# A change to a kernel

A Trainium2 kernel in Tile. Each change is traced through the code before it is run; then its result is given, and at the end why.

## The inputs

From the reference program:

~~~python
D_MODEL = 2048
BATCH = 1
SEQ = 256
DEPTH = 1
N_META = 16
D_MIX = D_MODEL
D_S5 = D_MIX // 2
S5_GROUP = 16
S5_GROUPS = D_S5 // S5_GROUP
S5_STATE = 64
D_ML = D_MIX - D_S5
ML_HEADS = 8
ML_DV = D_ML // ML_HEADS
ML_DK = ML_DV // 2
ML_CHUNK = 64
META_PAD = (-N_META) % ML_CHUNK
QK_CONV = 3
C_QK = 2 * ML_HEADS * ML_DK
C_GATES = 4 * ML_HEADS
D_IN = D_S5 + C_QK + D_ML + D_ML + C_GATES
D_FF = 5632
FFN_CONV = 3
EPS = 1e-6
NEG = -1e30
kernel_name = 'hybrid_s5_mlstm_encoder'
_first_inputs = setup_inputs
_narrow_inputs = setup_inputs
~~~

## The kernel

This version passes the check below. Parts that the changes do not touch are left out, as marked.

~~~python
from contextlib import ExitStack
import numpy as np
import concourse.bass as bass
import concourse.tile as tile
from concourse import mybir
from concourse._compat import with_exitstack
F32 = mybir.dt.float32
F32R = mybir.dt.float32r
AF = mybir.ActivationFunctionType
ALU = mybir.AluOpType
PSUM = bass.MemoryType.PSUM
DRAM = bass.MemoryType.DRAM
P = 128
D = 2048
SEQ = 256
META = 16
L = SEQ + META
KD = D // P
T0 = META - 2
N = L - T0
HEADS = 8
FF = 5632
NF = FF // P
NH = NF // 2
T = 4
C = L // T
NP = 32
EPS = 1e-6
NEG = -1e30
CUTS = [256, 1024]
MAGIC = 12582912.0
# ... lines 32 to 34 left out
PI_CLAMP = 3.1415925
VEC = {}
_o = 0
for _n, _w in (("g_mix", KD), ("g_ffn", KD), ("g_fin", KD), ("cw", 3 * NF), ("cb", NF), ("qw", 24), ("qb", 8),
               ("b_glu", 8), ("g_s5", 8), ("g_head", 8), ("d", 32), ("b_gate", 1)):
    VEC[_n] = (_o, _o + _w)
    _o += _w
NVEC = _o
CST = {}
_o = 0
for _n, _w in (("ident", P), ("mcol", 1), ("gm", 2), ("gs", 2), ("eye", 16), ("em", 72), ("mf", 256), ("mb", N)):
    CST[_n] = (_o, _o + _w)
    _o += _w
NCST = _o
NC0 = CST["mf"][0]
def shape_constants():
# ... lines 51 to 63 left out
    c[i, o + 32 + i // 16] = 1.0
    c[:, CST["mcol"][0]] = np.where(i % 16 == 15, 0.0, NEG)
    o = CST["gm"][0]
    c[i, o + (i // 16) % 2] = 1.0
    o = CST["gs"][0]
    c[i, o + i // 64] = 1.0
    o = CST["eye"][0]
    c[i, o + i % 16] = 1.0
    return c
def prepare(inp):
# ... lines 74 to 77 left out
    vec = np.zeros((P, NVEC), np.float32)
    def put(n, a):
        vec[:, VEC[n][0]:VEC[n][1]] = a
    put("g_mix", col(f("norm_mix_g")[0]))
# ... lines 82 to 88 left out
    put("g_s5", col(f("s5_out_g")[0]))
    put("g_head", f("ml_head_g")[0].T)
    put("d", np.tile(f("s5_d")[0].reshape(32, 32).T, (4, 1)))
    gb = f("ml_gate_b")[0]
# ... lines 93 to 100 left out
    wa = np.concatenate([wg, w[:, :4096]], 1)
    def tiles(a, kb, mb):
        k, m = a.shape
        return np.ascontiguousarray(
            a.reshape(k // (kb * P), kb, P, m // (mb * P), mb, P).transpose(0, 3, 2, 4, 1, 5)
        ).reshape(k // (kb * P) * (m // (mb * P)), P, mb * kb * P)
# ... lines 107 to 110 left out
        "win": tiles(wa, KD, 1),
# ... lines 112 to 117 left out
    G = 64
# ... lines 119 to 127 left out
    b = b.reshape(2, 2, 8, 4, 2, 64, 16)
    bt = b.transpose(2, 4, 6, 3, 1, 0, 5)
    bt = np.broadcast_to(bt[:, None], (8, 4) + bt.shape[1:]).reshape(8, P, 4 * 2 * 2 * 64)
    out["bt"] = bt
    bs = b.transpose(2, 4, 5, 3, 1, 0, 6)
    c = np.stack([f("s5_c_re")[0], f("s5_c_im")[0]]).reshape(2, 2, 8, 4, 2, 16, 64)
    cs = c.transpose(2, 4, 6, 3, 1, 0, 5)
    both = lambda a: np.stack([a, a[:, :, :, :, :, ::-1]], 3)
# ... lines 136 to 140 left out
def body(ctx: ExitStack, tc: tile.TileContext, A: dict, out: bass.AP, dbg: dict = {}):
    nc = tc.nc
    V, S, G = nc.vector, nc.scalar, nc.gpsimd
    def dump(name, ap):
        if name in dbg:
            nc.sync.dma_start(dbg[name], ap)
    def pool(name, side="left", **kw):
        e = ExitStack()
        p = e.enter_context(tc.tile_pool(name=name, bufs=1, side=side, reuse_waits="tile", **kw))
        return e, p
    cp = ctx.enter_context(tc.tile_pool(name="cp", bufs=1, side="left"))
    st = ctx.enter_context(tc.tile_pool(name="st", bufs=1, side="left"))
    ps = ctx.enter_context(tc.tile_pool(name="ps", bufs=1, space=PSUM))
    dr = ctx.enter_context(tc.tile_pool(name="dr", bufs=1, space=DRAM))
    e_lq, lq = pool("lq")
    e_ls, ls = pool("ls")
    e_rx, rx = pool("rx", "right")
    def bank(tag):
        return ps.tile([P, 512], F32, tag=tag, name="ps_" + tag, bufs={"mm": 2, "s5": 3, "ml": 2, "acc": 1}[tag])
    def ring(p, tag, bufs):
        return lambda name, shape=(P, L), dt=F32: p.tile(list(shape), dt, tag=tag, bufs=bufs, name=name)
    l4 = ring(lq, "l4", 8)
    r1m = ring(lq, "r1m", 4)
    r1g = ring(lq, "r1g", 6)
    ST = ls.tile([P, 64, 2, C + 1], F32, name="ST")
    e_li, li = pool("li")
    a4 = ring(li, "a4", 2)
    s2 = ring(li, "s2", 6)
    hp = tc.high_priority
    vec = cp.tile([P, NVEC], F32, name="vec")
    cst = cp.tile([P, NC0], F32, name="cst")
    ones = cp.tile([P, P], F32, name="ones")
    er = cp.tile([P, 80], F32, name="er")
    epsc = cp.tile([P, 1], F32, name="epsc")
    hpi = cp.tile([P, 1], F32, name="hpi")
# ... lines 176 to 179 left out
    G.memset(hpi, float(np.pi / 2))
    def vc(n, i=0):
        o = VEC[n][0] + i
        return vec[:, o:o + 1]
    def kc(n):
        return cst[:, CST[n][0]:CST[n][1]]
    ident = kc("ident")
    last_raw = [None]
    def stream(src, n):
        pieces = []
        with hp():
            for j in range(0, n, 8):
                pieces.append(piece(src[:, j * P:j * P + min(8, n - j) * P], [min(8, n - j) * P]))
        return getter(pieces)
    def piece(src, cuts):
        raw = st.tile([P, 1024], F32, tag="raw", bufs=3, name="raw")
        hi = st.tile([P, 1024], F32R, tag="hi", bufs=3, name="hi")
        lo = st.tile([P, 1024], F32R, tag="lo", bufs=3, name="lo")
        a = 0
        for b in cuts:
            last_raw[0] = nc.sync.dma_start(raw[:, a:b], src[:, a:b])
            S.activation(hi[:, a:b], raw[:, a:b], AF.Copy)
            V.tensor_tensor(out=lo[:, a:b], in0=raw[:, a:b], in1=hi.bitcast(F32)[:, a:b], op=ALU.subtract)
            a = b
        return hi, lo
    def getter(pieces):
        def get(i):
            h, l = pieces[i // 8]
            s = slice((i % 8) * P, (i % 8) * P + P)
            return h[:, s], l[:, s]
        return get
    def mm3(out_ap, get, rhs, n, w0=0, first=True, last=True):
        for i in range(n):
            h, l = get(w0 + i)
            xh, xl = rhs(i)
            nc.tensor.matmul(out_ap, h, xh, start=(first and i == 0), stop=False)
            nc.tensor.matmul(out_ap, h, xl, start=False, stop=False)
            nc.tensor.matmul(out_ap, l, xh, start=False, stop=(last and i == n - 1))
    def mm2(bank_, get, hilo, n, cols):
        both = bank_.rearrange("p (j t) -> p j t", j=2)
        for i in range(n):
            h, l = get(i)
            x = hilo(i)
            nc.tensor.matmul(both[:, :, :cols], h, x, start=(i == 0), stop=False)
            nc.tensor.matmul(both[:, 1, :cols], l, x[:, 0, :], start=False, stop=(i == n - 1))
        return both[:, 0, :cols], both[:, 1, :cols]
    def behind(a, b):
        tc.add_manual_dep(a.ins, b.ins.name, mybir.DependencyInfo(
            mybir.DependencyClass.NoSync, mybir.DependencyReason.DATA), reason="order")
    def split(hi, lo, src, g):
        S.activation(hi, src, AF.Copy, scale=g)
        V.scalar_tensor_tensor(out=lo, in0=src, scalar=g, in1=hi.bitcast(F32), op0=ALU.mult, op1=ALU.subtract)
    def rstd(dst, acc, scale, rows=P):
        S.activation(dst, acc, AF.Sqrt, scale=scale, bias=epsc[:rows])
        V.reciprocal(out=dst, in_=dst)
    Xh = rx.tile([P, KD, L], F32R, name="Xh")
    Xl = rx.tile([P, KD, L], F32R, name="Xl")
    R = cp.tile([P, L], F32, name="R")
    par = a4("par", [P, 3, P])
    xcs = []
    def x_load(q, a=0, b=4):
        if a == 0:
            xcs.append(l4("xc", [P, 4, L]))
        return nc.sync.dma_start(xcs[q][:, a:b], A["xt"][:, 4 * q + a:4 * q + b, :])
    def x_split(q, a=0, b=4):
        for j in range(a, b):
            k = 4 * q + j
            split(Xh[:, k, :], Xl[:, k, :], xcs[q][:, j, :], vc("g_mix", k))
# ... lines 248 to 261 left out
        get0 = getter(pieces)
# ... lines 263 to 267 left out
    behind(nc.sync.dma_start(cst, A["cst"][:, :NC0]), xd)
    STf = ST.rearrange("p a r c -> p (a r c)")
    bts = [STf[:, 4416 + 1024 * i:5440 + 1024 * i] for i in range(4)]
    def X(t0, t1):
        return lambda i: (Xh[:, i, t0:t1], Xl[:, i, t0:t1])
    def win_block(b, t0=0):
        get = get0 if b == 0 else stream(A["win"][b], KD)
        p = bank("mm")
        mm3(p[:, :L - t0], get, X(t0, L), KD)
        return p
    pg = win_block(0)
    gsb = r1g("gsb")
# ... lines 280 to 286 left out
    G.tensor_tensor(out=gsb, in0=gsb, in1=R, op=ALU.mult)
    dump("R", R)
    def s5_tables():
        def pair(name):
            t = l4(name, [P, 2, 2, P])
            return t[:, 0], t[:, 1]
# ... lines 293 to 303 left out
        ang, n_ = w1[:, 0, :], w1[:, 1, :]
        S.activation(dt, ldt, AF.Exp)
        V.tensor_scalar(out=are, in0=are, scalar1=-1e-4, scalar2=0.0, op0=ALU.min, op1=ALU.add)
        V.tensor_tensor(out=mag, in0=are, in1=dt, op=ALU.mult)
        V.tensor_tensor(out=ang, in0=aim, in1=dt, op=ALU.mult)
        S.activation(mag, mag, AF.Exp)
        V.tensor_scalar(out=n_, in0=ang, scalar1=float(1.0 / (2.0 * np.pi)), scalar2=MAGIC, op0=ALU.mult, op1=ALU.add)
        V.tensor_scalar(out=n_, in0=n_, scalar1=MAGIC, scalar2=0.0, op0=ALU.subtract, op1=ALU.add)
        for c in (TWO_PI_1, TWO_PI_2, TWO_PI_3):
            V.scalar_tensor_tensor(out=ang, in0=n_, scalar=-c, in1=ang, op0=ALU.mult, op1=ALU.add)
        V.tensor_scalar(out=ang, in0=ang, scalar1=PI_CLAMP, scalar2=-PI_CLAMP, op0=ALU.min, op1=ALU.max)
        sn, cs = w2[:, 0, :], w2[:, 1, :]
        S.activation(cs, ang, AF.Abs)
        S.activation(cs, cs, AF.Sin, scale=-1.0, bias=hpi)
        S.activation(sn, ang, AF.Sin)
        G.tensor_tensor(out=l1[:, 0, :], in0=mag, in1=cs, op=ALU.mult)
        G.tensor_tensor(out=l1[:, 1, :], in0=mag, in1=sn, op=ALU.mult)
        a1, a2 = w3[:, 0, :], w3[:, 1, :]
        den, p_ = w1[:, 0, :], w1[:, 1, :]
        G.tensor_tensor(out=a1, in0=are, in1=are, op=ALU.mult)
        G.tensor_tensor(out=a2, in0=aim, in1=aim, op=ALU.mult)
        G.tensor_tensor(out=den, in0=a1, in1=a2, op=ALU.add)
        V.reciprocal(out=den, in_=den)
        V.tensor_scalar(out=p_, in0=l1[:, 0, :], scalar1=-1.0, scalar2=0.0, op0=ALU.add, op1=ALU.add)
        G.tensor_tensor(out=a1, in0=p_, in1=are, op=ALU.mult)
        G.tensor_tensor(out=a2, in0=l1[:, 1, :], in1=aim, op=ALU.mult)
        G.tensor_tensor(out=a1, in0=a1, in1=a2, op=ALU.add)
        G.tensor_tensor(out=z[:, 0, :], in0=a1, in1=den, op=ALU.mult)
        G.tensor_tensor(out=a1, in0=l1[:, 1, :], in1=are, op=ALU.mult)
        G.tensor_tensor(out=a2, in0=p_, in1=aim, op=ALU.mult)
        G.tensor_tensor(out=a1, in0=a1, in1=a2, op=ALU.subtract)
        G.tensor_tensor(out=z[:, 1, :], in0=a1, in1=den, op=ALU.mult)
        def cmul(o, a, b, c0, c1):
            s = slice(c0, c1)
            G.tensor_tensor(out=w0[:, :, s], in0=a[:, :, s], in1=b[:, :, s], op=ALU.mult)
            G.tensor_tensor(out=w1[:, :, s], in0=a[:, :, s], in1=b[:, ::-1, s], op=ALU.mult)
            G.tensor_tensor(out=o[:, 0, s], in0=w0[:, 0, s], in1=w0[:, 1, s], op=ALU.subtract)
            G.tensor_tensor(out=o[:, 1, s], in0=w1[:, 0, s], in1=w1[:, 1, s], op=ALU.add)
# ... lines 342 to 350 left out
        td = dr.tile([4, 2, NP, 2, 2, 64], F32, name="td")
        for k in range(1, 5):
            for d in range(2):
                s = 4 - k if d == 0 else k - 1
                for g in range(2):
                    r0 = 64 * g + 32 * d
                    nc.sync.dma_start(
                        td[s, g, :, d].rearrange("j r p -> j (r p)"),
                        tkc[k - 1][r0:r0 + 32].rearrange("a r p -> a (r p)"))
        cmul(lam[2], l1, l1, 0, 64)
        cmul(lam[3], lam[2], l1, 0, 64)
# ... lines 362 to 366 left out
        for nm, src in ((4, lam[4]), (8, l8), (12, l12), (16, l16)):
            a = cp.tile([P, 64], F32, name=f"l{nm}r")
            b = cp.tile([P, 64, 2], F32, name=f"l{nm}i")
# ... lines 370 to 373 left out
        la = cp.tile([P, 64, 2, 4], F32, name="la")
        lb = cp.tile([P, 64, 2, 4], F32, name="lb")
# ... lines 376 to 391 left out
        za = cp.tile([P, 64, 2], F32, name="za")
        zb = cp.tile([P, 64, 2], F32, name="zb")
# ... lines 394 to 401 left out
    tb = s5_tables()
# ... lines 403 to 410 left out
    U = lq.tile([P, NP, C], F32, name="U")
    G.memset(ST[:, 0:32, :, 0:1], 0.0)
    ud = dr.tile([4, 2, P, T, C], F32, name="ud")
    un2 = ring(lq, "un2", 2)
    unp = {}
    def u_block(m):
        p = win_block(1 + m)
        if m % 2 == 0:
            unp[0] = un2("un", [P, 2, T, C])
        un = unp[0]
        with hp():
            uo = un[:, m % 2].rearrange("p s c -> p c s")
            src = p[:, :L].rearrange("p (c s) -> p c s", s=T)
            if m == 0:
                S.copy(uo, src)
                src = uo
            V.tensor_tensor(out=uo, in0=src, in1=R.rearrange("p (c s) -> p c s", s=T), op=ALU.mult)
        if m % 2 == 0:
            return
        b = m // 2
        nc.sync.dma_start(ud[b].rearrange("m p s c -> p m (s c)"), un.rearrange("p m s c -> p m (s c)"))
        for s in range(T):
            nc.sync.dma_start(U[32 * s:32 * s + 32, 8 * b:8 * b + 8, :],
                              ud[b, :, :, s, :].rearrange("m (q g) c -> g (m q) c", q=4))
    def in_coefs(hb, tb):
        t = s2("tcf", [P, 4, 2, 64])
        if hb < 8:
            b = bts[hb // 2][:, (hb % 2) * 512:(hb % 2) * 512 + 512].rearrange("p (q r k) -> p q r k", q=4, r=2)
        else:
            b = s2("bcf", [P, 4, 2, 64])
        nc.sync.dma_start(t.rearrange("p q r k -> p (q r k)"),
                          tb["td"][:, :, 2 * hb:2 * hb + 2].rearrange("s g j d r p -> (s g) (j d r p)")
                          .unsqueeze(1).to_broadcast([8, 16, 512]))
        if hb >= 8:
            nc.sync.dma_start(b.rearrange("p q r k -> p (q r k)"), A["bt"][hb // 2, :, (hb % 2) * 512:(hb % 2) * 512 + 512])
        pp = l4("pp", [P, 2, 4, 2, 64])
        p1, p2 = pp[:, 0], pp[:, 1]
        V.tensor_tensor(out=p1, in0=t, in1=b, op=ALU.mult)
        G.tensor_tensor(out=p2, in0=t, in1=b[:, :, ::-1, :], op=ALU.mult)
        V.tensor_tensor(out=p1[:, :, 0, :], in0=p1[:, :, 0, :], in1=p1[:, :, 1, :], op=ALU.subtract)
        G.tensor_tensor(out=p1[:, :, 1, :], in0=p2[:, :, 0, :], in1=p2[:, :, 1, :], op=ALU.add)
        ic = a4("ic", [P, 8, 2, 64])
        gm = kc("gm")
        pf = p1.rearrange("p q r k -> p (q r) k")
        S.activation(ic[:, :, 0, :], pf, AF.Copy, scale=gm[:, 0:1])
        V.tensor_scalar(out=ic[:, :, 1, :], in0=pf, scalar1=gm[:, 1:2], scalar2=0.0, op0=ALU.mult, op1=ALU.add)
        return ic.rearrange("p (q d r) g k -> p q d r (g k)", q=2, d=2)
    def in_proj(hb, ic):
        for q in range(2):
            j = 2 * hb + q
            p = bank("s5")
            pv = p[:, :4 * C].rearrange("p (d r c) -> p d r c", d=2, r=2)
            for d in range(2):
                rhs = U[:, j, :] if d == 0 else U[:, j, ::-1]
                for ri in range(2):
                    nc.tensor.matmul(pv[:, d, ri, :], ic[:, q, d, ri, :], rhs, start=True, stop=True)
            S.copy(ST[:, 2 * j:2 * j + 2, :, 1:], pv)
    n4 = C // 4
    def cstep(lr, li, h, dst, src, n, last):
        t1 = l4("t1", [P, 32, 2, n4])[:, :, :, :n]
        t2 = l4("t2", [P, 32, 2, n4])[:, :, :, :n]
        sl = slice(32 * h, 32 * h + 32)
        V.tensor_tensor(out=t1, in0=src, in1=lr[:, sl].unsqueeze(2).unsqueeze(3).to_broadcast([P, 32, 2, n]), op=ALU.mult)
        G.tensor_tensor(out=t2, in0=src[:, :, ::-1, :], in1=li[:, sl, :].unsqueeze(3).to_broadcast([P, 32, 2, n]), op=ALU.mult)
        V.tensor_tensor(out=dst, in0=dst, in1=t1, op=ALU.add)
        last.tensor_tensor(out=dst, in0=dst, in1=t2, op=ALU.add)
    def sv(h, j, a0, a1):
        return ST[:, 32 * h:32 * h + 32, :, 1 + j + 4 * a0:1 + j + 4 * (a1 - 1) + 1:4]
    def rec_local(tb, h):
        for j in range(1, 4):
            cstep(*tb[4], h, sv(h, j, 0, n4), sv(h, j - 1, 0, n4), n4, V)
    def rec_carry(tb):
        lr, li = tb[16]
        for a in range(1, n4):
            t1 = cp.tile([P, 64, 2], F32, tag="q1", bufs=2, name="q1")
            t2 = cp.tile([P, 64, 2], F32, tag="q2", bufs=2, name="q2")
            src = ST[:, :, :, 4 * a]
            dst = ST[:, :, :, 4 * a + 4]
            G.tensor_tensor(out=t1, in0=src, in1=lr.unsqueeze(2).to_broadcast([P, 64, 2]), op=ALU.mult)
            G.tensor_tensor(out=t2, in0=src[:, :, ::-1], in1=li, op=ALU.mult)
            G.tensor_tensor(out=t1, in0=t1, in1=t2, op=ALU.add)
            G.tensor_tensor(out=dst, in0=dst, in1=t1, op=ALU.add)
    def rec_spread(tb, h):
        for j in range(3):
            cstep(*tb[4 * j + 4], h, sv(h, j, 1, n4), sv(h, 3, 0, n4 - 1), n4 - 1, G)
    rows = {}
    def gate_rows():
        S.activation(gsb, gsb, AF.Identity, bias=vc("b_gate"))
        x = gsb[64:104, :]
        e = r1g("ge")[:40]
        lf = r1g("glf")[:40]
        c = r1g("gc")
        M = r1g("gM")
        em = lq.tile([P, L], F32, name="em")
        G.memset(c, 0.0)
        S.activation(e, x, AF.Abs)
        S.activation(e, e, AF.Exp, scale=-1.0)
        S.activation(e, e, AF.Ln, bias=1.0)
        V.tensor_scalar(out=lf, in0=x, scalar1=0.0, scalar2=0.0, op0=ALU.min, op1=ALU.add)
        V.tensor_tensor(out=lf, in0=lf, in1=e, op=ALU.subtract)
        F = r1g("gF")[:40]
        o1 = ones[:40, 0:1].to_broadcast([40, L])
        G.memset(F, 0.0)
        G.memset(M, 0.0)
        V.tensor_tensor_scan(out=F[0:8], data0=o1[0:8], data1=lf[0:8], initial=0.0, op0=ALU.mult, op1=ALU.add)
        V.tensor_tensor_scan(out=F[32:40, ::-1], data0=o1[32:40], data1=lf[32:40, ::-1], initial=0.0, op0=ALU.mult, op1=ALU.add)
        V.tensor_tensor(out=c[0:40], in0=gsb[0:40], in1=F, op=ALU.subtract)
        V.tensor_tensor_scan(out=M[0:8], data0=o1[0:8], data1=c[0:8], initial=NEG, op0=ALU.mult, op1=ALU.max)
        V.tensor_tensor_scan(out=M[32:40, ::-1], data0=o1[32:40], data1=c[32:40, ::-1], initial=NEG, op0=ALU.mult, op1=ALU.max)
        V.tensor_tensor(out=em[:40], in0=F, in1=M[:40], op=ALU.add)
        S.activation(em[:40], em[:40], AF.Exp, scale=-1.0)
        S.mul(M, M, -1.0)
        nmd = dr.tile([40, L], F32, name="nmd")
        nmm = dr.tile([2, 8, 16, L], F32, name="nmm")
        nc.sync.dma_start(nmd, M[:40])
        for d in range(2):
            nc.sync.dma_start(nmm[d], M[32 * d:32 * d + 8].unsqueeze(1).to_broadcast([8, 16, L]))
        cT = lq.tile([P, 2, 40], F32, name="cT")
        for i in range(2):
            pc = bank("ml")
            nc.tensor.matmul(pc[:, :40], c[:, META + 128 * i:META + 128 * i + 128], ident[:, :40], start=True, stop=True)
            S.copy(cT[:, i, :], pc[:, :40])
        cmd = dr.tile([2, 8, 16], F32, name="cmd")
        cM = lq.tile([P, 2], F32, name="cM")
        for d in range(2):
            nc.sync.dma_start(cmd[d], c[32 * d:32 * d + 8, 0:16])
            nc.sync.dma_start(cM[:, d:d + 1], cmd[d].rearrange("h (s o) -> (h s) o", o=1))
        V.tensor_tensor(out=cM[:, 1:2], in0=cM[:, 1:2], in1=kc("mcol"), op=ALU.add)
        rows.update(em=em, nmd=nmd, nmm=nmm, cT=cT, cM=cM)
        dump("em", em[:40])
        dump("cT", cT)
    def qk_block(m):
        t0 = T0 if m < 4 else 0
# ... lines 544 to 561 left out
    vm = lq.tile([P, 8, META], F32, name="vm")
    vmt = lq.tile([P, P], F32, name="vmt")
# ... lines 564 to 584 left out
    def o_block(h):
        p = win_block(25 + h, T0)
        o = osb[h // 4][:, h % 4, :]
        with hp():
            V.tensor_tensor(out=o, in0=p[:, :N], in1=R[:, T0:], op=ALU.mult)
    def o_gates():
        for o in osb:
            S.activation(o, o, AF.Sigmoid)
    ml = {}
    er_ = lambda r: er[:, 40 - r:80 - r]
    def ml_meta():
# ... lines 596 to 604 left out
        nb2 = lq.tile([P, 2], F32, name="nb2")
# ... lines 606 to 611 left out
        V.scalar_tensor_tensor(out=pm[:, 1:N], in0=sm[:, 1:N], scalar=0.125, in1=pm[:, 1:N], op0=ALU.mult, op1=ALU.mult)
        V.scalar_tensor_tensor(out=pm[:, N + 1:N + 2], in0=sm[:, 1:2], scalar=0.125, in1=pm[:, N + 1:N + 2], op0=ALU.mult, op1=ALU.mult)
# ... lines 614 to 616 left out
        em = kc("em")
# ... lines 618 to 629 left out
        G.tensor_tensor(out=mk[:, :256], in0=nb[:, 0, 2:], in1=kh("mf"), op=ALU.add)
        G.tensor_tensor(out=mk[:, 256:], in0=nb[:, 1, :], in1=kh("mb"), op=ALU.add)
# ... lines 632 to 648 left out
        G.tensor_tensor(out=sm[:, 0:128], in0=af[:, 128:], in1=bf, op=ALU.add)
        G.tensor_tensor(out=sm[:, 128:], in0=ab, in1=bb[:, 0:130], op=ALU.add)
# ... lines 651 to 667 left out
    def ml_norm():
        rec = r1g("rec", [P, N])[:40]
        S.activation(rec, ml["den"][:40, :N], AF.Abs)
        V.tensor_tensor(out=rec, in0=rec, in1=rows["em"][:40, T0:], op=ALU.max)
        V.reciprocal(out=rec, in_=rec)
        rd = dr.tile([40, N], F32, name="rd")
# ... lines 674 to 688 left out
        rsd = dr.tile([8, N], F32, name="rsd")
# ... lines 690 to 704 left out
    yd = dr.tile([4, 2, 2, T, 16, 4, C], F32, name="yd")
    ysp = {}
    ed = cp.tile([P, 32, 16], F32, name="ed")[:32]
    G.tensor_tensor(out=ed, in0=kc("eye")[:32].unsqueeze(1).to_broadcast([32, 32, 16]),
                    in1=vec[:32, VEC["d"][0]:VEC["d"][1]].unsqueeze(2).to_broadcast([32, 32, 16]), op=ALU.mult)
    def s5_coefs(m, tb):
        gs = kc("gs")
        kp = bank("s5")
        po = bank("s5")
        mo0 = [None, None]
        mkp = None
        for i in range(2):
# ... lines 717 to 720 left out
            zz = zr("zz", [P, 2, 8, 16])
            z1, z2 = zz[:, 0], zz[:, 1]
            zx = zr("zx", [P, 8, 2, 16])
            flat = lambda a: a[:, d0:d0 + 4].rearrange("p d r -> p (d r)").unsqueeze(2).to_broadcast([P, 8, 16])
            cb = lambda a, sw: bc[:, a, sw].rearrange("p d r h -> p (d r) h")
            G.tensor_tensor(out=z1, in0=cb(1, 0), in1=flat(tb["za"]), op=ALU.mult)
            G.tensor_tensor(out=z2, in0=cb(1, 1), in1=flat(tb["zb"]), op=ALU.mult)
            G.tensor_tensor(out=z1, in0=z1, in1=z2, op=ALU.add)
            for g in range(2):
                S.activation(zx[:, :, g, :], z1, AF.Copy, scale=gs[:, g:g + 1])
            c1 = c1r("c1", [P, 8, 4, 16])
            c2 = c2r("c2", [P, 8, 4, 16])
            lam = lambda t: t[:, d0:d0 + 4].rearrange("p d r k -> p (d r) k").unsqueeze(3).to_broadcast([P, 8, 4, 16])
# ... lines 734 to 737 left out
            for q in range(2):
                qq = 2 * i + q
                j = 4 * m + qq
                for n_, (dd, ri) in enumerate(((1, 0), (1, 1), (0, 0), (0, 1))):
                    c0 = 0 if dd == 1 else 48
                    w = (2 * q + dd) * 2 + ri
                    mk_ = nc.tensor.matmul(
                        kp[:32, 112 * qq + c0:112 * qq + c0 + 64],
                        zx[:, w].rearrange("p g h -> p (g h)"),
                        c1[:, w].rearrange("p k h -> p (k h)"),
                        start=(n_ == 0), stop=(n_ == 3), skip_group_check=True)
                    if mkp is not None:
                        behind(mk_, mkp)
                    mkp = mk_
# ... lines 752 to 764 left out
        k4 = kp[:32, :448].rearrange("p (q k h) -> p q k h", q=4, k=7)
        V.tensor_tensor(out=k4[:, :, 3, :], in0=k4[:, :, 3, :], in1=ed[:, 4 * m:4 * m + 4, :], op=ALU.add)
        gx = gxr("gx", [P, 4, 2, 7, 16])[:32]
        gm = kc("gm")
        S.activation(gx[:, :, 0], k4, AF.Copy, scale=gm[:32, 0:1])
        V.tensor_scalar(out=gx[:, :, 1], in0=k4, scalar1=gm[:32, 1:2], scalar2=0.0, op0=ALU.mult, op1=ALU.add)
        m0 = m0r("m0", [P, 4, P])
        for s in range(T):
            nc.sync.dma_start(m0[32 * s:32 * s + 32].rearrange("p q (g c) -> p (q g) c", g=2),
                              gx[:, :, :, 3 - s:7 - s].rearrange("p q g k h -> p (q g) (k h)"))
        return po, m0
    def s5_out(m, po, m0):
        for q in range(4):
            nc.tensor.matmul(po[:, q * C:q * C + C], m0[:, q, :], U[:, 4 * m + q, :], start=False, stop=(q == 3),
                             skip_group_check=True)
        if m % 2 == 0:
            ysp[0] = un2("ysc", [P, 2, 4 * C])
        ysc = ysp[0]
        S.copy(ysc[:, m % 2], po[:, :4 * C])
        if m % 2 == 0:
            return
        b = m // 2
        for g in range(2):
            nc.sync.dma_start(yd[b, g].rearrange("m t h q c -> (t h) m (q c)"), ysc[64 * g:64 * g + 64])
        for q in range(4):
            for g in range(2):
                r0 = 32 * q + 16 * g
                nc.sync.dma_start(U[r0:r0 + 16, 8 * b:8 * b + 8, :], yd[b, g, :, :, :, q, :].rearrange("m t h c -> h (m t) c"))
    def s5_gelu(m):
        if m == 0:
            s5["yg"] = l2b.tile([P, 2, 8, L], F32R, name="yg")
        yg = s5["yg"]
        g = U[:, 4 * m:4 * m + 4, :].rearrange("p t c -> p (t c)")
        S.activation(g, g, AF.Gelu_apprx_tanh)
        S.copy(yg[:, 0, m, :], g)
        V.tensor_tensor(out=yg[:, 1, m, :], in0=g, in1=yg[:, 0, m, :].bitcast(F32), op=ALU.subtract)
    def s5_glu():
        yg = s5["yg"]
        y5 = l2a.tile([P, 2, 8, L], F32R, name="y5")
        acc = r1g("s5acc")
        for b in range(4):
            get = stream(A["wglu"][b], 16)
            for i in range(2):
                m = 2 * b + i
                p = bank("mm")
                mm3(p[:, :L], get, lambda k: (yg[:, 0, k, :], yg[:, 1, k, :]), 8, 8 * i)
                sg = r1m("sg")
                with hp():
                    S.activation(sg, p[:, :L], AF.Sigmoid, bias=vc("b_glu", m))
                V.tensor_tensor(out=sg, in0=sg, in1=U[:, 4 * m:4 * m + 4, :].rearrange("p t c -> p (t c)"), op=ALU.mult)
                tok = lambda j: y5[:, j, m, :].rearrange("p (c s) -> p s c", s=T)
                split(tok(0), tok(1), sg.rearrange("p (s c) -> p s c", s=T), vc("g_s5", m))
                sq = acc if m == 0 else r1m("sq5")
                S.activation(sq, sg, AF.Square)
                if m:
                    G.tensor_tensor(out=acc, in0=acc, in1=sq, op=ALU.add)
        pa = bank("s5")
        nc.tensor.matmul(pa[:, :L], ones, acc, start=True, stop=True)
        R5 = r1g("R5")
        rstd(R5.rearrange("p (c s) -> p s c", s=T), pa[:, :L].rearrange("p (s c) -> p s c", s=T), 1.0 / 1024)
        s5.update(y5=y5, R5=R5)
        dump("y5", y5.bitcast(F32))
    def s5_in(m):
        for hb in (2 * m, 2 * m + 1):
            in_proj(hb, in_coefs(hb, tb))
# ... lines 830 to 849 left out
    zr = ring(lo_, "z", 4)
    gxr = ring(lo_, "gx", 2)
    m0r = ring(lq, "m0", 2)
# ... lines 853 to 875 left out
    h1 = rh.tile([P, KD, N], F32, name="h1")
# ... lines 877 to 881 left out
    ch = hs.tile([P, NCST - NC0], F32, name="ch")
    nc.sync.dma_start(ch, A["cst"][:, NC0:])
    def kh(n):
        return ch[:, CST[n][0] - NC0:CST[n][1] - NC0]
# ... lines 886 to 891 left out
    y5, R5 = s5["y5"], s5["R5"]
    for m in range(8):
        get = stream(A["wout"][8 + m], 16)
# ... lines 895 to 909 left out
    e_rh2, rh2 = pool("rh2", "right")
    X2t = rh2.tile([P, KD, 2, N], F32R, name="X2")
    X2h, X2l = X2t[:, :, 0, :], X2t[:, :, 1, :]
    acc2 = rh2.tile([P, N], F32, name="acc2")
    for m in range(8):
        get = stream(A["wout"][m], 16)
# ... lines 916 to 929 left out
    e_fp, fp = pool("fp")
    f1 = lambda name, n=N: fp.tile([P, n], F32, tag="f1", bufs=8, name=name)
    pa = bank("acc")
    X2 = lambda t0: (lambda i: (X2h[:, i, t0:], X2l[:, i, t0:]))
    accf = fp.tile([P, SEQ], F32, name="accf")
    R2 = fp.tile([P, N], F32, name="R2")
    for hf in range(2):
        a2 = fp.tile([P, NH, 2, SEQ], F32R, tag="a2", bufs=1, name="a2")
        for fi in range(NH):
# ... lines 939 to 956 left out
            mm2(p, get, lambda i: X2t[:, i, :, 2:], KD, SEQ)
            u = fp.tile([P, 2, SEQ], F32, tag="u2", bufs=2, name="u2")
            V.tensor_tensor(out=u, in0=p.rearrange("p (j t) -> p j t", j=2), in1=t.unsqueeze(1).to_broadcast([P, 2, SEQ]), op=ALU.mult)
            G.tensor_tensor(out=t, in0=u[:, 0, :], in1=u[:, 1, :], op=ALU.add)
            S.copy(a2[:, fi, 0, :], t)
            V.tensor_tensor(out=a2[:, fi, 1, :], in0=t, in1=a2[:, fi, 0, :].bitcast(F32), op=ALU.subtract)
        for m in range(KD):
            p = bank("mm")
            get = stream(A["wd"][hf * KD + m], NH)
            hm = h1[:, m, 2:]
            for part in mm2(p, get, lambda k: a2[:, k], NH, SEQ):
                V.tensor_tensor(out=hm, in0=hm, in1=part, op=ALU.add)
# ... lines 969 to 976 left out
    pa = bank("acc")
# ... lines 978 to 997 left out
def kernel(**inputs):
    import concourse.bacc as _bacc
    from concourse.bass_utils import run_bass_kernel_spmd as _run
    arrays = prepare(inputs)
    nc = _bacc.Bacc("TRN2", target_bir_lowering=False, num_devices=1)
    aps = {n: nc.dram_tensor(n, a.shape, mybir.dt.from_np(a.dtype), kind="ExternalInput").ap() for n, a in arrays.items()}
    o = nc.dram_tensor("out", (D, SEQ), F32, kind="ExternalOutput").ap()
    with tile.TileContext(nc, schedule_with_timeline_sim=True) as tc:
        body(tc, aps, o)
    r = _run(nc, [arrays], core_ids=[0])
    return np.ascontiguousarray(r.results[0]["out"].T)[None]
~~~

## The check

Each version is built for the chip and then run in the instruction-level simulator with its race detector on. The run must end, and the outputs must be finite and agree with the reference within bounds. A version can fail by a data race, a semaphore race, a deadlock, NaN or inf, wrong values, a read of memory that it has not written, or a refusal by the build. The simulator fills memory that was never written with NaN and refuses most reads of bytes that still belong to an earlier tile. Tile gives a tile its slot at its first write; tiles of one tag take their slots in the order in which the code first writes them, while other ready work may be reordered; a deadlock over slots is found when the kernel is built.

## Change 1, to the kernel above

~~~diff
--- before.py
+++ after.py
@@ -24,6 +24,8 @@
 NH = NF // 2
 T = 4
 C = L // T
+A17 = C // 4
+UW = C + 2 * (A17 - 1)
 NP = 32
 EPS = 1e-6
 NEG = -1e30
@@ -42,7 +44,7 @@
 NVEC = _o
 CST = {}
 _o = 0
-for _n, _w in (("ident", P), ("mcol", 1), ("gm", 2), ("gs", 2), ("eye", 16), ("em", 72), ("mf", 256), ("mb", N)):
+for _n, _w in (("ident", P), ("mcol", 1), ("eye", 16), ("em", 72), ("mf", 256), ("mb", N)):
     CST[_n] = (_o, _o + _w)
     _o += _w
 NCST = _o
@@ -63,10 +65,6 @@
     o = CST["em"][0]
     c[i, o + 32 + i // 16] = 1.0
     c[:, CST["mcol"][0]] = np.where(i % 16 == 15, 0.0, NEG)
-    o = CST["gm"][0]
-    c[i, o + (i // 16) % 2] = 1.0
-    o = CST["gs"][0]
-    c[i, o + i // 64] = 1.0
     o = CST["eye"][0]
     c[i, o + i % 16] = 1.0
     return c
@@ -88,7 +86,9 @@
     put("b_glu", col(f("s5_b_glu")[0]))
     put("g_s5", col(f("s5_out_g")[0]))
     put("g_head", f("ml_head_g")[0].T)
-    put("d", np.tile(f("s5_d")[0].reshape(32, 32).T, (4, 1)))
+    dk = np.zeros((4, 32, 32), np.float32)
+    dk[:2, :16] = f("s5_d")[0].reshape(32, 2, 16).transpose(1, 2, 0)
+    put("d", dk.reshape(P, 32))
     gb = f("ml_gate_b")[0]
     place = {0: 0, 2: 32, 1: 64, 3: 96}
     o = VEC["b_gate"][0]
@@ -127,7 +127,7 @@
     b = np.stack([f("s5_b_re")[0], f("s5_b_im")[0]])
     b = b.reshape(2, 2, 8, 4, 2, 64, 16)
     bt = b.transpose(2, 4, 6, 3, 1, 0, 5)
-    bt = np.broadcast_to(bt[:, None], (8, 4) + bt.shape[1:]).reshape(8, P, 4 * 2 * 2 * 64)
+    bt = np.broadcast_to(bt[:, :, :, None], bt.shape[:3] + (4,) + bt.shape[3:]).reshape(8, P, 4 * 2 * 2 * 64)
     out["bt"] = bt
     bs = b.transpose(2, 4, 5, 3, 1, 0, 6)
     c = np.stack([f("s5_c_re")[0], f("s5_c_im")[0]]).reshape(2, 2, 8, 4, 2, 16, 64)
@@ -162,10 +162,10 @@
     l4 = ring(lq, "l4", 8)
     r1m = ring(lq, "r1m", 4)
     r1g = ring(lq, "r1g", 6)
-    ST = ls.tile([P, 64, 2, C + 1], F32, name="ST")
+    ST = ls.tile([P, 64, 2, C], F32, name="ST")
     e_li, li = pool("li")
     a4 = ring(li, "a4", 2)
-    s2 = ring(li, "s2", 6)
+    s2 = ring(li, "s2", 5)
     hp = tc.high_priority
     vec = cp.tile([P, NVEC], F32, name="vec")
     cst = cp.tile([P, NC0], F32, name="cst")
@@ -215,14 +215,6 @@
             nc.tensor.matmul(out_ap, h, xh, start=(first and i == 0), stop=False)
             nc.tensor.matmul(out_ap, h, xl, start=False, stop=False)
             nc.tensor.matmul(out_ap, l, xh, start=False, stop=(last and i == n - 1))
-    def mm2(bank_, get, hilo, n, cols):
-        both = bank_.rearrange("p (j t) -> p j t", j=2)
-        for i in range(n):
-            h, l = get(i)
-            x = hilo(i)
-            nc.tensor.matmul(both[:, :, :cols], h, x, start=(i == 0), stop=False)
-            nc.tensor.matmul(both[:, 1, :cols], l, x[:, 0, :], start=False, stop=(i == n - 1))
-        return both[:, 0, :cols], both[:, 1, :cols]
     def behind(a, b):
         tc.add_manual_dep(a.ins, b.ins.name, mybir.DependencyInfo(
             mybir.DependencyClass.NoSync, mybir.DependencyReason.DATA), reason="order")
@@ -267,7 +259,7 @@
         behind(nc.sync.dma_start(par, A["par"]), xd)
     behind(nc.sync.dma_start(cst, A["cst"][:, :NC0]), xd)
     STf = ST.rearrange("p a r c -> p (a r c)")
-    bts = [STf[:, 4416 + 1024 * i:5440 + 1024 * i] for i in range(4)]
+    bts = [STf[:, 64 * C + 1024 * i:64 * C + 1024 * i + 1024] for i in range(4)]
     def X(t0, t1):
         return lambda i: (Xh[:, i, t0:t1], Xl[:, i, t0:t1])
     def win_block(b, t0=0):
@@ -348,14 +340,14 @@
             c = r1g(f"tkc{i}", [P, 2, 64])
             S.copy(c, t[:, :, 64:128])
             tkc.append(c)
-        td = dr.tile([4, 2, NP, 2, 2, 64], F32, name="td")
+        td = dr.tile([2, 4, NP, 2, 2, 64], F32, name="td")
         for k in range(1, 5):
             for d in range(2):
                 s = 4 - k if d == 0 else k - 1
                 for g in range(2):
                     r0 = 64 * g + 32 * d
                     nc.sync.dma_start(
-                        td[s, g, :, d].rearrange("j r p -> j (r p)"),
+                        td[g, s, :, d].rearrange("j r p -> j (r p)"),
                         tkc[k - 1][r0:r0 + 32].rearrange("a r p -> a (r p)"))
         cmul(lam[2], l1, l1, 0, 64)
         cmul(lam[3], lam[2], l1, 0, 64)
@@ -408,91 +400,95 @@
         G.memset(o[:, 0, 0:1], 0.0)
     G.memset(kE[64:128], 0.0)
     G.memset(kO[0:64], 0.0)
-    U = lq.tile([P, NP, C], F32, name="U")
+    U = lq.tile([P, NP, UW], F32, name="U")
+    U0 = A17 - 1
     G.memset(ST[:, 0:32, :, 0:1], 0.0)
-    ud = dr.tile([4, 2, P, T, C], F32, name="ud")
-    un2 = ring(lq, "un2", 2)
+    ud = dr.tile([4, 2, P, T, UW], F32, name="ud")
+    un2 = ring(li, "un2", 2)
+    ysr = ring(lq, "ysc", 2)
     unp = {}
     def u_block(m):
         p = win_block(1 + m)
         if m % 2 == 0:
-            unp[0] = un2("un", [P, 2, T, C])
+            unp[0] = un2("un", [P, 2, T, UW])
         un = unp[0]
         with hp():
-            uo = un[:, m % 2].rearrange("p s c -> p c s")
-            src = p[:, :L].rearrange("p (c s) -> p c s", s=T)
+            uo = un[:, m % 2, :, U0:U0 + C].rearrange("p s (j a) -> p a j s", j=4)
+            src = p[:, :L].rearrange("p (a j s) -> p a j s", s=T, j=4)
             if m == 0:
                 S.copy(uo, src)
                 src = uo
-            V.tensor_tensor(out=uo, in0=src, in1=R.rearrange("p (c s) -> p c s", s=T), op=ALU.mult)
+            V.tensor_tensor(out=uo, in0=src, in1=R.rearrange("p (a j s) -> p a j s", s=T, j=4), op=ALU.mult)
         if m % 2 == 0:
             return
         b = m // 2
+        with hp():
+            for mm in range(2):
+                S.copy(un[:, mm, :, 0:U0], un[:, mm, :, U0 + 3 * A17:U0 + 4 * A17 - 1])
+                S.copy(un[:, mm, :, U0 + C:], un[:, mm, :, U0 + 1:U0 + A17])
         nc.sync.dma_start(ud[b].rearrange("m p s c -> p m (s c)"), un.rearrange("p m s c -> p m (s c)"))
-        for s in range(T):
-            nc.sync.dma_start(U[32 * s:32 * s + 32, 8 * b:8 * b + 8, :],
-                              ud[b, :, :, s, :].rearrange("m (q g) c -> g (m q) c", q=4))
+        nc.sync.dma_start(U[:, 8 * b:8 * b + 8, :], ud[b].rearrange("m (q x) s c -> (x s) (m q) c", q=4))
     def in_coefs(hb, tb):
         t = s2("tcf", [P, 4, 2, 64])
         if hb < 8:
             b = bts[hb // 2][:, (hb % 2) * 512:(hb % 2) * 512 + 512].rearrange("p (q r k) -> p q r k", q=4, r=2)
         else:
             b = s2("bcf", [P, 4, 2, 64])
-        nc.sync.dma_start(t.rearrange("p q r k -> p (q r k)"),
-                          tb["td"][:, :, 2 * hb:2 * hb + 2].rearrange("s g j d r p -> (s g) (j d r p)")
-                          .unsqueeze(1).to_broadcast([8, 16, 512]))
+        for g in range(2):
+            nc.sync.dma_start(t[64 * g:64 * g + 64].rearrange("p q r k -> p (q r k)"),
+                              tb["td"][g, :, 2 * hb:2 * hb + 2].rearrange("s j d r p -> s (j d r p)")
+                              .unsqueeze(0).to_broadcast([16, 4, 512]))
         if hb >= 8:
             nc.sync.dma_start(b.rearrange("p q r k -> p (q r k)"), A["bt"][hb // 2, :, (hb % 2) * 512:(hb % 2) * 512 + 512])
-        pp = l4("pp", [P, 2, 4, 2, 64])
-        p1, p2 = pp[:, 0], pp[:, 1]
+        p1 = a4("ic", [P, 4, 2, 64])
+        p2 = l4("pp", [P, 4, 2, 64])
         V.tensor_tensor(out=p1, in0=t, in1=b, op=ALU.mult)
         G.tensor_tensor(out=p2, in0=t, in1=b[:, :, ::-1, :], op=ALU.mult)
         V.tensor_tensor(out=p1[:, :, 0, :], in0=p1[:, :, 0, :], in1=p1[:, :, 1, :], op=ALU.subtract)
         G.tensor_tensor(out=p1[:, :, 1, :], in0=p2[:, :, 0, :], in1=p2[:, :, 1, :], op=ALU.add)
-        ic = a4("ic", [P, 8, 2, 64])
-        gm = kc("gm")
-        pf = p1.rearrange("p q r k -> p (q r) k")
-        S.activation(ic[:, :, 0, :], pf, AF.Copy, scale=gm[:, 0:1])
-        V.tensor_scalar(out=ic[:, :, 1, :], in0=pf, scalar1=gm[:, 1:2], scalar2=0.0, op0=ALU.mult, op1=ALU.add)
-        return ic.rearrange("p (q d r) g k -> p q d r (g k)", q=2, d=2)
+        return p1.rearrange("p (q d) r k -> p q d r k", q=2)
     def in_proj(hb, ic):
         for q in range(2):
             j = 2 * hb + q
             p = bank("s5")
-            pv = p[:, :4 * C].rearrange("p (d r c) -> p d r c", d=2, r=2)
+            pv = p[:, :4 * C - 4].rearrange("p (d r c) -> p d r c", d=2, r=2)
             for d in range(2):
-                rhs = U[:, j, :] if d == 0 else U[:, j, ::-1]
+                uj = U[:, j, 0:C - 1] if d == 0 else U[:, j, UW - C + 1:][:, ::-1]
                 for ri in range(2):
-                    nc.tensor.matmul(pv[:, d, ri, :], ic[:, q, d, ri, :], rhs, start=True, stop=True)
+                    for g in range(2):
+                        gg = slice(64 * g, 64 * g + 64)
+                        nc.tensor.matmul(pv[gg, d, ri, :], ic[gg, q, d, ri, :], uj[gg], start=True, stop=True)
             S.copy(ST[:, 2 * j:2 * j + 2, :, 1:], pv)
-    n4 = C // 4
     def cstep(lr, li, h, dst, src, n, last):
-        t1 = l4("t1", [P, 32, 2, n4])[:, :, :, :n]
-        t2 = l4("t2", [P, 32, 2, n4])[:, :, :, :n]
+        t1 = l4("t1", [P, 32, 2, n])
+        t2 = l4("t2", [P, 32, 2, n])
         sl = slice(32 * h, 32 * h + 32)
         V.tensor_tensor(out=t1, in0=src, in1=lr[:, sl].unsqueeze(2).unsqueeze(3).to_broadcast([P, 32, 2, n]), op=ALU.mult)
         G.tensor_tensor(out=t2, in0=src[:, :, ::-1, :], in1=li[:, sl, :].unsqueeze(3).to_broadcast([P, 32, 2, n]), op=ALU.mult)
         V.tensor_tensor(out=dst, in0=dst, in1=t1, op=ALU.add)
         last.tensor_tensor(out=dst, in0=dst, in1=t2, op=ALU.add)
     def sv(h, j, a0, a1):
-        return ST[:, 32 * h:32 * h + 32, :, 1 + j + 4 * a0:1 + j + 4 * (a1 - 1) + 1:4]
+        o = (A17 * (j + 1)) if j < 3 else 1
+        return ST[:, 32 * h:32 * h + 32, :, o + a0:o + a1]
     def rec_local(tb, h):
         for j in range(1, 4):
-            cstep(*tb[4], h, sv(h, j, 0, n4), sv(h, j - 1, 0, n4), n4, V)
+            n = A17 - j // 3
+            cstep(*tb[4], h, sv(h, j, 0, n), sv(h, j - 1, 0, n), n, V)
     def rec_carry(tb):
         lr, li = tb[16]
-        for a in range(1, n4):
+        for a in range(1, A17 - 1):
             t1 = cp.tile([P, 64, 2], F32, tag="q1", bufs=2, name="q1")
             t2 = cp.tile([P, 64, 2], F32, tag="q2", bufs=2, name="q2")
-            src = ST[:, :, :, 4 * a]
-            dst = ST[:, :, :, 4 * a + 4]
-            G.tensor_tensor(out=t1, in0=src, in1=lr.unsqueeze(2).to_broadcast([P, 64, 2]), op=ALU.mult)
-            G.tensor_tensor(out=t2, in0=src[:, :, ::-1], in1=li, op=ALU.mult)
-            G.tensor_tensor(out=t1, in0=t1, in1=t2, op=ALU.add)
-            G.tensor_tensor(out=dst, in0=dst, in1=t1, op=ALU.add)
+            src = ST[:, :, :, a]
+            dst = ST[:, :, :, a + 1]
+            with hp():
+                V.tensor_tensor(out=t1, in0=src, in1=lr.unsqueeze(2).to_broadcast([P, 64, 2]), op=ALU.mult)
+                V.tensor_tensor(out=t2, in0=src[:, :, ::-1], in1=li, op=ALU.mult)
+                V.tensor_tensor(out=dst, in0=dst, in1=t1, op=ALU.add)
+                V.tensor_tensor(out=dst, in0=dst, in1=t2, op=ALU.add)
     def rec_spread(tb, h):
         for j in range(3):
-            cstep(*tb[4 * j + 4], h, sv(h, j, 1, n4), sv(h, 3, 0, n4 - 1), n4 - 1, G)
+            cstep(*tb[4 * j + 4], h, sv(h, j, 1, A17), sv(h, 3, 0, A17 - 1), A17 - 1, G)
     rows = {}
     def gate_rows():
         S.activation(gsb, gsb, AF.Identity, bias=vc("b_gate"))
@@ -704,11 +700,10 @@
     s5 = {}
     yd = dr.tile([4, 2, 2, T, 16, 4, C], F32, name="yd")
     ysp = {}
-    ed = cp.tile([P, 32, 16], F32, name="ed")[:32]
-    G.tensor_tensor(out=ed, in0=kc("eye")[:32].unsqueeze(1).to_broadcast([32, 32, 16]),
-                    in1=vec[:32, VEC["d"][0]:VEC["d"][1]].unsqueeze(2).to_broadcast([32, 32, 16]), op=ALU.mult)
+    ed = cp.tile([P, 32, 16], F32, name="ed")[:64]
+    G.tensor_tensor(out=ed, in0=kc("eye")[:64].unsqueeze(1).to_broadcast([64, 32, 16]),
+                    in1=vec[:64, VEC["d"][0]:VEC["d"][1]].unsqueeze(2).to_broadcast([64, 32, 16]), op=ALU.mult)
     def s5_coefs(m, tb):
-        gs = kc("gs")
         kp = bank("s5")
         po = bank("s5")
         mo0 = [None, None]
@@ -720,14 +715,12 @@
             nc.sync.dma_start(bc.rearrange("p a b c d e -> p (a b c d e)"), A["bcs"][hb])
             zz = zr("zz", [P, 2, 8, 16])
             z1, z2 = zz[:, 0], zz[:, 1]
-            zx = zr("zx", [P, 8, 2, 16])
             flat = lambda a: a[:, d0:d0 + 4].rearrange("p d r -> p (d r)").unsqueeze(2).to_broadcast([P, 8, 16])
             cb = lambda a, sw: bc[:, a, sw].rearrange("p d r h -> p (d r) h")
             G.tensor_tensor(out=z1, in0=cb(1, 0), in1=flat(tb["za"]), op=ALU.mult)
             G.tensor_tensor(out=z2, in0=cb(1, 1), in1=flat(tb["zb"]), op=ALU.mult)
             G.tensor_tensor(out=z1, in0=z1, in1=z2, op=ALU.add)
-            for g in range(2):
-                S.activation(zx[:, :, g, :], z1, AF.Copy, scale=gs[:, g:g + 1])
+            zf = zz.rearrange("p a w h -> p (a w h)")
             c1 = c1r("c1", [P, 8, 4, 16])
             c2 = c2r("c2", [P, 8, 4, 16])
             lam = lambda t: t[:, d0:d0 + 4].rearrange("p d r k -> p (d r) k").unsqueeze(3).to_broadcast([P, 8, 4, 16])
@@ -741,14 +734,16 @@
                 for n_, (dd, ri) in enumerate(((1, 0), (1, 1), (0, 0), (0, 1))):
                     c0 = 0 if dd == 1 else 48
                     w = (2 * q + dd) * 2 + ri
-                    mk_ = nc.tensor.matmul(
-                        kp[:32, 112 * qq + c0:112 * qq + c0 + 64],
-                        zx[:, w].rearrange("p g h -> p (g h)"),
-                        c1[:, w].rearrange("p k h -> p (k h)"),
-                        start=(n_ == 0), stop=(n_ == 3), skip_group_check=True)
-                    if mkp is not None:
-                        behind(mk_, mkp)
-                    mkp = mk_
+                    for g in range(2):
+                        gg = slice(64 * g, 64 * g + 64)
+                        mk_ = nc.tensor.matmul(
+                            kp[32 * g:32 * g + 32, 112 * qq + c0:112 * qq + c0 + 64],
+                            zf[gg, 16 * w:16 * w + 32],
+                            c1[gg, w].rearrange("p k h -> p (k h)"),
+                            start=(n_ == 0), stop=(n_ == 3), skip_group_check=True)
+                        if mkp is not None:
+                            behind(mk_, mkp)
+                        mkp = mk_
                 for dd in range(2):
                     for ri in range(2):
                         x = ST[:, 2 * j + dd, ri, 0:C]
@@ -762,23 +757,24 @@
                                 mo0[g] = mo
                             else:
                                 behind(mo, mo0[g])
-        k4 = kp[:32, :448].rearrange("p (q k h) -> p q k h", q=4, k=7)
+        k4 = kp[:64, :448].rearrange("p (q k h) -> p q k h", q=4, k=7)
         V.tensor_tensor(out=k4[:, :, 3, :], in0=k4[:, :, 3, :], in1=ed[:, 4 * m:4 * m + 4, :], op=ALU.add)
-        gx = gxr("gx", [P, 4, 2, 7, 16])[:32]
-        gm = kc("gm")
-        S.activation(gx[:, :, 0], k4, AF.Copy, scale=gm[:32, 0:1])
-        V.tensor_scalar(out=gx[:, :, 1], in0=k4, scalar1=gm[:32, 1:2], scalar2=0.0, op0=ALU.mult, op1=ALU.add)
-        m0 = m0r("m0", [P, 4, P])
+        gx = gxr("gx", [P, 4, 7, 16])[:64]
+        S.copy(gx, k4)
+        m0 = m0r("m0", [P, 4, 64])
         for s in range(T):
-            nc.sync.dma_start(m0[32 * s:32 * s + 32].rearrange("p q (g c) -> p (q g) c", g=2),
-                              gx[:, :, :, 3 - s:7 - s].rearrange("p q g k h -> p (q g) (k h)"))
+            for g in range(2):
+                nc.sync.dma_start(m0[64 * g + s:64 * g + 64:T],
+                                  gx[32 * g:32 * g + 16, :, 3 - s:7 - s].rearrange("p q k h -> p q (k h)"))
         return po, m0
     def s5_out(m, po, m0):
         for q in range(4):
-            nc.tensor.matmul(po[:, q * C:q * C + C], m0[:, q, :], U[:, 4 * m + q, :], start=False, stop=(q == 3),
-                             skip_group_check=True)
+            for g in range(2):
+                gg = slice(64 * g, 64 * g + 64)
+                nc.tensor.matmul(po[gg, q * C:q * C + C], m0[gg, q, :], U[gg, 4 * m + q, U0:U0 + C], start=False,
+                                 stop=(q == 3), skip_group_check=True)
         if m % 2 == 0:
-            ysp[0] = un2("ysc", [P, 2, 4 * C])
+            ysp[0] = ysr("ysc", [P, 2, 4 * C])
         ysc = ysp[0]
         S.copy(ysc[:, m % 2], po[:, :4 * C])
         if m % 2 == 0:
@@ -789,15 +785,16 @@
         for q in range(4):
             for g in range(2):
                 r0 = 32 * q + 16 * g
-                nc.sync.dma_start(U[r0:r0 + 16, 8 * b:8 * b + 8, :], yd[b, g, :, :, :, q, :].rearrange("m t h c -> h (m t) c"))
+                nc.sync.dma_start(U[r0:r0 + 16, 8 * b:8 * b + 8, U0:U0 + C], yd[b, g, :, :, :, q, :].rearrange("m t h c -> h (m t) c"))
     def s5_gelu(m):
         if m == 0:
             s5["yg"] = l2b.tile([P, 2, 8, L], F32R, name="yg")
         yg = s5["yg"]
-        g = U[:, 4 * m:4 * m + 4, :].rearrange("p t c -> p (t c)")
+        g = U[:, 4 * m:4 * m + 4, U0:U0 + C]
+        yv = lambda i: yg[:, i, m, :].rearrange("p (t c) -> p t c", t=T)
         S.activation(g, g, AF.Gelu_apprx_tanh)
-        S.copy(yg[:, 0, m, :], g)
-        V.tensor_tensor(out=yg[:, 1, m, :], in0=g, in1=yg[:, 0, m, :].bitcast(F32), op=ALU.subtract)
+        S.copy(yv(0), g)
+        V.tensor_tensor(out=yv(1), in0=g, in1=yv(0).bitcast(F32), op=ALU.subtract)
     def s5_glu():
         yg = s5["yg"]
         y5 = l2a.tile([P, 2, 8, L], F32R, name="y5")
@@ -811,9 +808,11 @@
                 sg = r1m("sg")
                 with hp():
                     S.activation(sg, p[:, :L], AF.Sigmoid, bias=vc("b_glu", m))
-                V.tensor_tensor(out=sg, in0=sg, in1=U[:, 4 * m:4 * m + 4, :].rearrange("p t c -> p (t c)"), op=ALU.mult)
-                tok = lambda j: y5[:, j, m, :].rearrange("p (c s) -> p s c", s=T)
-                split(tok(0), tok(1), sg.rearrange("p (s c) -> p s c", s=T), vc("g_s5", m))
+                gt = r1m("sgt")
+                V.tensor_tensor(out=gt.rearrange("p (a j s) -> p a j s", s=T, j=4), in0=sg.rearrange("p (s j a) -> p a j s", s=T, j=4),
+                                in1=U[:, 4 * m:4 * m + 4, U0:U0 + C].rearrange("p s (j a) -> p a j s", j=4), op=ALU.mult)
+                sg = gt
+                split(y5[:, 0, m, :], y5[:, 1, m, :], sg, vc("g_s5", m))
                 sq = acc if m == 0 else r1m("sq5")
                 S.activation(sq, sg, AF.Square)
                 if m:
@@ -821,7 +820,7 @@
         pa = bank("s5")
         nc.tensor.matmul(pa[:, :L], ones, acc, start=True, stop=True)
         R5 = r1g("R5")
-        rstd(R5.rearrange("p (c s) -> p s c", s=T), pa[:, :L].rearrange("p (s c) -> p s c", s=T), 1.0 / 1024)
+        rstd(R5, pa[:, :L], 1.0 / 1024)
         s5.update(y5=y5, R5=R5)
         dump("y5", y5.bitcast(F32))
     def s5_in(m):
@@ -908,8 +907,8 @@
     e_hs.close()
     ym = ml["y"]
     e_rh2, rh2 = pool("rh2", "right")
-    X2t = rh2.tile([P, KD, 2, N], F32R, name="X2")
-    X2h, X2l = X2t[:, :, 0, :], X2t[:, :, 1, :]
+    X2h = rh2.tile([P, KD, N], F32R, name="X2h")
+    X2l = rh2.tile([P, KD, N], F32R, name="X2l")
     acc2 = rh2.tile([P, N], F32, name="acc2")
     for m in range(8):
         get = stream(A["wout"][m], 16)
@@ -934,7 +933,8 @@
     accf = fp.tile([P, SEQ], F32, name="accf")
     R2 = fp.tile([P, N], F32, name="R2")
     for hf in range(2):
-        a2 = fp.tile([P, NH, 2, SEQ], F32R, tag="a2", bufs=1, name="a2")
+        ah = fp.tile([P, NH, SEQ], F32R, tag="ah", bufs=1, name="ah")
+        al = fp.tile([P, NH, SEQ], F32R, tag="al", bufs=1, name="al")
         for fi in range(NH):
             f = NH * hf + fi
             get = stream(A["wg"][f], KD)
@@ -954,18 +954,16 @@
             G.tensor_tensor(out=t, in0=t, in1=R2[:, 2:], op=ALU.mult)
             get = stream(A["wu"][f], KD)
             p = bank("mm")
-            mm2(p, get, lambda i: X2t[:, i, :, 2:], KD, SEQ)
-            u = fp.tile([P, 2, SEQ], F32, tag="u2", bufs=2, name="u2")
-            V.tensor_tensor(out=u, in0=p.rearrange("p (j t) -> p j t", j=2), in1=t.unsqueeze(1).to_broadcast([P, 2, SEQ]), op=ALU.mult)
-            G.tensor_tensor(out=t, in0=u[:, 0, :], in1=u[:, 1, :], op=ALU.add)
-            S.copy(a2[:, fi, 0, :], t)
-            V.tensor_tensor(out=a2[:, fi, 1, :], in0=t, in1=a2[:, fi, 0, :].bitcast(F32), op=ALU.subtract)
+            mm3(p[:, :SEQ], get, X2(2), KD)
+            V.tensor_tensor(out=t, in0=t, in1=p[:, :SEQ], op=ALU.mult)
+            S.copy(ah[:, fi, :], t)
+            V.tensor_tensor(out=al[:, fi, :], in0=t, in1=ah[:, fi, :].bitcast(F32), op=ALU.subtract)
         for m in range(KD):
             p = bank("mm")
             get = stream(A["wd"][hf * KD + m], NH)
+            mm3(p[:, :SEQ], get, lambda k: (ah[:, k, :], al[:, k, :]), NH)
             hm = h1[:, m, 2:]
-            for part in mm2(p, get, lambda k: a2[:, k], NH, SEQ):
-                V.tensor_tensor(out=hm, in0=hm, in1=part, op=ALU.add)
+            V.tensor_tensor(out=hm, in0=hm, in1=p[:, :SEQ], op=ALU.add)
             if hf == 1:
                 sq = accf if m == 0 else f1("sqf", SEQ)
                 S.activation(sq, hm, AF.Square)
~~~

### Trace

1. Hunks in order.
 - Constants: `A17 = 17`, `UW = 68 + 32 = 100`; "gm" and "gs" leave CST, so NC0 shrinks by 4 columns.
 - `prepare`: "d" moves to partition 32g+h; `bt` puts the shift s innermost.
 - Pools: `ST` loses a column, `s2` goes 6 to 5, `un2` moves from `lq` to `li`, and `ysr` takes its former place in `lq`.
 - `mm2` is removed; `bts` offsets become 4352 + 1024i; `td` is [g, s, ...].
 - `u_block`, `in_coefs`, `in_proj`, `cstep`, `sv`, `rec_*`: permuted chunk order, 64-row matmuls, recurrence on V.
 - `ed`, `s5_coefs`, `s5_out`: unmasked operands, one matmul per g, m0 [P, 4, 64].
 - `s5_gelu`, `s5_glu`: windowed U, reorder into `sgt`.
 - FFN: `X2t` becomes X2h and X2l, `a2` becomes ah and al, `mm2` becomes `mm3`.

2. `u_block`. `src` is "(a j s)", so token 16a+4j+s and chunk c = 4a+j. It lands in `un` column 16 + 17j + a. The left pad 0:16 copies 67:83 (j=3, a=0..15). The right pad 84:100 copies 17:33 (j=0, a=1..16). With 16:84 written by V, all 100 columns of both m halves exist before the DMA to `ud`. The operands have three free dims. Nothing is unwritten.

3. U load: "m (q x) s c -> (x s) (m q) c". Strides: x 400, s 100, and 4·100 = 400, so they merge; m 51200, q 12800, and 4·12800 = 51200, so they merge too. Partition is 4x+s with x in 0..31, that is 64g + 4h + s. Slot is 8b+4m+q, as before. Shapes are [128, 8, 100] on both sides.

4. Do the coefficients use that partition order? `bt[:, :, :, None]` inserts s after (g, h): partition 64g+4h+s. `t[64g:64g+64]` is filled from [16 (step 0), 4, 512], which gives 4h+s. `td[g, s, :, d]` is written with the same indices that are read back, and 2·2·2·64 = 512. Shapes differ in rank (64 against 16×4), but the removed line likewise joined 128 to 8×16, with equal totals. Consistent.

5. `p1` now serves as the matmul operand. Its r=0 half is overwritten by V after both products, with r=1 still the product im·im, then G writes r=1 from p2. That is the complex product. Tile orders G's write after V's read.

6. `in_proj`, forward. U columns 0:67 go to ST columns 1..67. U 0..15 (j=3, a=0..15) go to ST 1..16; j=0 to 17..33; j=1 to 34..50; j=2 to 51..67. `sv` starts at 17, 34, 51 and, for j=3, at 1. Match. Column 0 is the zero state; its memset for rows 32:64 is not in the printed lines.

7. `in_proj`, backward. `U[:, j, 33:][:, ::-1]` runs 99..84 (j=0, a=16..1), 83..67 (j=3, a=16..0), then j=2, then j=1. Reversed time has a'=16−a, j'=3−j, giving j'=3 (a'=0..15), then 0, 1, 2. The same layout results.

8. Recurrence. `rec_local`: j=1,2 use n=17; j=3 uses n = 17−1 = 16, writing ST 1..16 from 51..66. `rec_carry`: a=1 takes ST[1] to ST[2]; a=8 takes 8 to 9; a=15 takes 15 to 16; state 17 would follow every chunk and is not needed. `rec_spread`: j=2 writes 52..67 from 1..16 with tb[12]. The last index is 67 of 68. The read `ST[..., 0:C]` gives, for j=0, ST[a] (state after chunk 4a−1), and for j=1 ST[17+a]. So the output columns are in (j a) order, like U's central window. Correct values.

9. Matmuls on rows 64g to PSUM partitions 64g: K=64, M=64, N=67. Could g=0 and g=1 collide in one bank? They are different row tiles, and queue order between different row tiles is not by itself a completion guarantee. The Trainium skill's PSUM page measures the collision per bank × 32-partition quadrant, with different quadrants clean; it also quotes a vendor rule by bank for row tiles. Here outputs are 0:64 and 64:128, disjoint quadrants. The `start=True` clears are also per quadrant, so g=1 cannot clear g=0's bits. A stricter simulator rule remains a residual risk. In `s5_coefs`, `mo0[g]` shows two g matmuls already present, but their lines are partly left out.

10. `kp`. lhsT `zf[gg, 16w:16w+32]`: w=0 covers 0:32, w=7 covers 112:144, reaching z2's first 16 columns, which G has written. Rows 16..31 of each block are therefore finite surplus. Outputs sit at partitions 0 and 32, starts that match column tiles. For each qq, the start at n_=0 covers columns 0:64; n_=2 covers 48:112, adding on 48:64 and overwriting 64:112 where bits are clear. `behind(mk_, mkp)` chains them in order, and g=0, g=1 use separate quadrants. Removing the mask is sound, as contraction is over only 64 rows.

11. `ed`: vec row 32g+h holds d[j, g, h]; eye row p has a one at p%16 = h. Surplus rows have d=0. V reads only one PSUM input and writes fp32. `gx` is written on 64 partitions by ScalarE; the DMA reads 32g:32g+16.

12. `m0[64g+s:64g+64:4]` selects 16 rows 64g+4h+s; eight DMAs cover all 128 rows. Source [16, 4, 64] equals destination [16, 4, 64]. The partition step of 4 is in dim 0 of a DMA operand; the SBUF page confines its one-row step rule to compute engines. The window k=3−s..6−s gives output time t against input s, and m0 rows match U's. `po` gets `start=False` in its own half.

13. Return to U: `U[..., U0:U0+C]` gets (m t) slots with permuted columns. The pads are no longer read then. In `s5_gelu` the views are [128, 4, 68] on both sides. In `s5_glu` sg is "(s j a)", U "s (j a)", and gt "(a j s)" is natural token order. So y5, acc and R5 become natural together, and the removed permutes in `split` and `rstd` agree.

14. Slots. `r1m` has 4: sg, sgt, sq5 per trip, each freed within the trip. `s2` needs two per call for hb≥8 and has 5. `a4` has 2, one p1 per call. `ysc` has its own ring. No hold cycle appears in printed lines; other users in left-out lines cannot be ruled on.

15. Space: U +4096, m0 −2048, ST −512, un2 +6400 in `li`, s2 −2048, a4 up to −4096. Growth is about 1.8 KiB on the left side; the full total cannot be formed. `bts` ends at 8448 of 8704 words.

16. FFN: ah and al equal a2 in bytes. `mm3` writes 256 columns, with `X2(2)` giving [128, 256]. V adds one PSUM part once. X2h and X2l keep the shapes of the removed views; each name written in the left-out lines stays defined. The wg path needs 258 columns, so two halves would exceed 512 and `mm2` cannot be used there.

17. Weighing. No certain fault was found. The riskiest new access is the pair of row tiles writing one PSUM bank in `in_proj`; `pv[gg, d, ri, :]` with `gg = slice(64 * g, 64 * g + 64)` keeps quadrants disjoint. Space and left-out uses follow. The forecast is a pass.

Verdict before the run: it passes the check (chance of passing: 74 in 100).

### Result

The version passed the check. It also gave the right result on a Trainium2 chip.

## Why change 1 passed

A near version was refused by the build:

~~~text
AssertionError: scalar_tensor_tensor: in0 lowers to [[272, 128], [1, 17], [17, 4], [68, 4]], which has 3 free dimensions of more than one element; the compiler back end takes at most two besides the partition dimension (contiguous dimensions merge: slice or rearrange the operand so that they do, or issue one scalar_tensor_tensor per outer index) (the compiler back end: "ScalarTensorTensor instruction requires 2D or 3D inputs")
  line 1027, in kernel: body(tc, aps, o)
  line 901, in body: s5_glu()
  line 835, in s5_glu: split(tok(0), tok(1), sg.rearrange("p (s j a) -> p a j s", s=T, j=4), vc("g_s5", m))
[cut]
~~~

From that version to this one (the hunks that bear on the fault; 10 others are left out):

~~~diff
--- before.py
+++ after.py
@@ -830,8 +809,9 @@
                 with hp():
                     S.activation(sg, p[:, :L], AF.Sigmoid, bias=vc("b_glu", m))
-                sv4 = sg.rearrange("p (s c) -> p s c", s=T)
-                V.tensor_tensor(out=sv4, in0=sv4, in1=U[:, 4 * m:4 * m + 4, U0:U0 + C], op=ALU.mult)
-                tok = lambda j: y5[:, j, m, :].rearrange("p (a j s) -> p a j s", s=T, j=4)
-                split(tok(0), tok(1), sg.rearrange("p (s j a) -> p a j s", s=T, j=4), vc("g_s5", m))
+                gt = r1m("sgt")
+                V.tensor_tensor(out=gt.rearrange("p (a j s) -> p a j s", s=T, j=4), in0=sg.rearrange("p (s j a) -> p a j s", s=T, j=4),
+                                in1=U[:, 4 * m:4 * m + 4, U0:U0 + C].rearrange("p s (j a) -> p a j s", j=4), op=ALU.mult)
+                sg = gt
+                split(y5[:, 0, m, :], y5[:, 1, m, :], sg, vc("g_s5", m))
                 sq = acc if m == 0 else r1m("sq5")
                 S.activation(sq, sg, AF.Square)
~~~

The easiest place to break was the return to token order in `s5_glu`. Permuting chunks to c = 17j + a makes `sg` "(s j a)", so token order needs strides 1, 17 and 68 over counts 17, 4 and 4. No two of these merge.

The near version passed that view straight to `split`, whose `V.scalar_tensor_tensor` then received in0 `[[272, 128], [1, 17], [17, 4], [68, 4]]`. The message names that line and states the deciding rule: at most two free dimensions for `scalar_tensor_tensor`.

This version permutes in the multiply by U: `V.tensor_tensor(out=gt.rearrange("p (a j s) -> p a j s", s=T, j=4), ...)`. Its `sg` input has three free dimensions and its U input has strides 1, 17 and 100. The build accepted three free dimensions for `tensor_tensor`: the multiply by `R` in `u_block` also writes strides 1, 17 and 100. The output, strides 16, 4 and 1, merges into one run of 272.

`split(y5[:, 0, m, :], y5[:, 1, m, :], sg, vc("g_s5", m))` therefore sees only flat operands. The starting kernel's `split` stayed within the limit: its input view "p (s c) -> p s c" merges into one run, and its output view "p (c s) -> p s c" has two free dimensions.

The trace in hindsight. The forecast was right. Step 13 decided the ordering: `sg`, U and `gt` agree, so `y5`, `acc` and `R5` are natural together. It checked values only; no step counted the free dimensions of the `split` operands, where the near version broke. Recounted: 1792 bytes of growth in step 15, 67 columns in steps 6 and 7, 258 columns doubled to 516 in step 16.

Steps 6, 14, 15 and 16 leave the memset of column 0 for `ST` rows 32:64, other slot users, the space total and the wg path to left-out lines; the pass settles these for this build. The two row tiles in one bank (step 9) write disjoint quadrants, and the chip run also gave the right result.

To carry over. When a layout permutation moves into an operand view, count the free dimensions left after merging for each instruction that takes it: `scalar_tensor_tensor` is refused above two, while `tensor_tensor` here took three.
